# A change to a kernel

A Trainium2 kernel in raw Bass. Each change is traced through the code before it is run; then its result is given, and at the end why.

## The inputs

From the reference program:

~~~python
D_MODEL = 1024
BATCH = 1
SEQ = 256
DEPTH = 2
GRID_W = 64
CTX_LEN = 256
HEAD_DIM = 64
BLOCK = 128
WINDOW = 128
ROPE_BASE = 10000.0
NORM_EPS = 1e-6
NEG_INF = -1e30
N_BRANCH = 4
BRANCH_WIDTH = 256
RW_HEADS = 4
RW_WIDTH = RW_HEADS * HEAD_DIM
RW_DECAY_LORA = 64
RW_AAA_LORA = 64
RW_MV_LORA = 32
RW_GATE_LORA = 128
RW_GN_EPS = 64e-5
SW_HEADS = 4
SW_KV_HEADS = 2
MLA_HEADS = 4
MLA_NOPE = 64
MLA_ROPE = 32
MLA_V = 64
MLA_Q_RANK = 256
MLA_KV_RANK = 128
GA_HEADS = 4
GA_KV_HEADS = 2
D_FF = 3584
N_EXPERTS = 8
TOP_K = 2
D_FF_EXPERT = 3584
MOE_BLOCK = 128
IN_WIDTHS = (4 * RW_WIDTH,
             SW_HEADS * HEAD_DIM, SW_KV_HEADS * HEAD_DIM, SW_KV_HEADS * HEAD_DIM,
             MLA_Q_RANK, MLA_KV_RANK, MLA_ROPE,
             GA_HEADS * HEAD_DIM, GA_KV_HEADS * HEAD_DIM, GA_KV_HEADS * HEAD_DIM,
             N_BRANCH * D_MODEL)
kernel_name = 'hybrid_flow_backbone'
~~~

The reference program's inputs, by name, type and shape:

~~~text
x: float32 [1, 256, 1024]
c: float32 [1, 1024]
ctx: float32 [1, 256, 1024]
c_ctx: float32 [1024]
w_mod: float32 [2, 1024, 6144]
b_mod: float32 [2, 6144]
norm1: float32 [2, 1024]
norm2: float32 [2, 1024]
w_in: float32 [2, 1024, 6560]
w_branch: float32 [2, 4, 256, 1024]
w_out: float32 [2, 1024, 1024]
rw_mu: float32 [2, 2, 1024]
rw_w0: float32 [2, 2, 256]
rw_w1: float32 [2, 2, 256, 64]
rw_w2: float32 [2, 2, 64, 256]
rw_a0: float32 [2, 2, 256]
rw_a1: float32 [2, 2, 256, 64]
rw_a2: float32 [2, 2, 64, 256]
rw_v0: float32 [1, 256]
rw_v1: float32 [1, 256, 32]
rw_v2: float32 [1, 32, 256]
rw_g1: float32 [2, 256, 128]
rw_g2: float32 [2, 128, 256]
rw_k_k: float32 [2, 256]
rw_k_a: float32 [2, 256]
rw_r_k: float32 [2, 256]
rw_ln_w: float32 [2, 256]
rw_ln_b: float32 [2, 256]
sw_sink: float32 [2, 4]
mla_q_norm: float32 [2, 256]
mla_w_uq: float32 [2, 256, 384]
mla_kv_norm: float32 [2, 128]
mla_w_ukv: float32 [2, 128, 512]
ga_q_norm: float32 [2, 64]
ga_k_norm: float32 [2, 64]
ffn_w1: float32 [1, 1024, 3584]
ffn_w3: float32 [1, 1024, 3584]
ffn_w2: float32 [1, 3584, 1024]
moe_router: float32 [1, 1024, 8]
moe_w1: float32 [1, 8, 1024, 3584]
moe_w3: float32 [1, 8, 1024, 3584]
moe_w2: float32 [1, 8, 3584, 1024]
final_norm: float32 [1024]
~~~

## The kernel

This version passes the check below. Parts that the changes do not touch are left out, as marked.

~~~python
import numpy as np
import concourse.bass as bass
from concourse import mybir
from contextlib import ExitStack
P = 128
D = 1024
KD = D // P
CTX = 256
LAT = 256
TOK = CTX + LAT
DEPTH = 2
# ... lines 12 to 18 stand in the diff
CH = 128
NCH = TOK // CH
HD = 64
EXPERTS = 8
FF = 3584
FT = FF // P
# ... lines 25 to 31 stand in the diff
BIG_PLACES = (1, 2)
PLACE_OF_PASS = (3, 1, 4, 2, 5, 6, 7)
LARGEST = BIG_PASSES[0]
LAST_TURN = 2
AGAIN = 5
PASSES = EXPERTS + AGAIN
MOD_UNITS = 6 * D // UC
NEG = -1e30
F32 = mybir.dt.float32
I32 = mybir.dt.int32
F32R = mybir.dt.float32r
VEC = {}
_n = 0
for _name, _w in (("c", 8), ("cc", 8), ("b_mod", 96), ("norm1", 16), ("norm2", 16), ("final", 8), ("mu", 32),
                  ("w0", 8), ("a0", 8), ("v0", 2), ("k_k", 4), ("k_a", 4), ("r_k", 4), ("ln_w", 4), ("ln_b", 4),
                  ("mla_q", 4), ("mla_kv", 2), ("ga_q", 2), ("ga_k", 2), ("sink", 8), ("eps", 1), ("eps_kk", 1),
                  ("eps_gn", 1)):
    VEC[_name] = _n
    _n += _w
NVEC = _n
SM = {}
_n = 0
for _name, _w in (("w1", 256), ("a1", 256), ("g1", 256), ("v1", 64), ("w2", 256), ("a2", 256), ("g2", 256),
                  ("v2", 256), ("uq", 768), ("ukv", 512)):
    SM[_name] = _n
    _n += _w
NSM = _n
CN = {}
_n = 0
for _name, _w in (("ones", 128), ("sel", 4), ("ident", 128), ("heads", 128), ("rot64", 128), ("rot96", 128), ("tri", 128),
                  ("cos64", 256), ("sin64", 256), ("cos96", 256), ("sin96", 256), ("band", 512),
                  ("strict0", 128), ("strict1", 128), ("incl0", 128), ("incl1", 128),
                  ("near0", 64), ("near1", 64), ("far0", 64), ("far1", 64), ("eye64", 64), ("iota", 256), ("lane8", 8), ("sel8", 8), ("place", 7), ("fold", MORE)):
    CN[_name] = _n
    _n += _w
NCN = _n
FIRST_CN = CN["heads"]
PROJ_UNITS, MERGE_UNITS, OUT_UNITS = 10, 20, 4
MIXER_UNITS = PROJ_UNITS + MERGE_UNITS + OUT_UNITS
FFN_IN_UNITS, FFN_OUT_UNITS = 2 * PAIRS, FT // 2
NORM_MOD_COUNT = 5
EARLY_RING = 4
DENSE_UNITS = EARLY_RING + 2 * (MOD_UNITS - 2 * D // UC) + 2 * D // UC - NORM_MOD_COUNT + 2 * MIXER_UNITS + FFN_IN_UNITS + FFN_OUT_UNITS
EARLY_MODS = 2 * D // UC
EARLY_ORDER = [m for pair in range(EARLY_MODS // 2) for m in (pair, EARLY_MODS // 2 + pair)]
NORM_MODS = ([(1, EARLY_MODS + n) for n in range(3)], [(1, EARLY_MODS + 3 + n) for n in range(2)])
NORM_MOD_TILES = ((0, 4, 16), (30, 34))
assert NORM_MOD_COUNT == sum(len(mods) for mods in NORM_MODS)
ATTENTION_MODS = ([(0, m) for m in range(EARLY_MODS, MOD_UNITS)] + [(1, m) for m in range(EARLY_MODS)],
                  [(1, m) for m in range(EARLY_MODS + NORM_MOD_COUNT, MOD_UNITS)])
ATTENTION_IN = [EARLY_RING + PROJ_UNITS]
ATTENTION_IN.append(ATTENTION_IN[0] + len(ATTENTION_MODS[0]) + MERGE_UNITS + OUT_UNITS + FFN_IN_UNITS + FFN_OUT_UNITS
                    + PROJ_UNITS)
MOD_AT = {(0, m): n for n, m in enumerate(EARLY_ORDER[:EARLY_RING])}
for _at, _mods in zip(ATTENTION_IN, ATTENTION_MODS):
    MOD_AT.update({lm: _at + n for n, lm in enumerate(_mods)})
LAYER_UNITS = tuple([at - PROJ_UNITS + u for u in range(PROJ_UNITS)] + [at + len(mods) + u for u in range(rest)]
                    for at, mods, rest in zip(ATTENTION_IN, ATTENTION_MODS,
                                              (MERGE_UNITS + OUT_UNITS + FFN_IN_UNITS + FFN_OUT_UNITS,
                                               MERGE_UNITS + OUT_UNITS)))
assert LAYER_UNITS[1][-1] == DENSE_UNITS - 1
HALVES = [(u, b) for units in LAYER_UNITS for u in units for b in range(2)]
LAYER_END = (2 * len(LAYER_UNITS[0]), len(HALVES))
LAYER_START = (0, LAYER_END[0])
ATT_AT, GATE_AT = 8, 2 * PROJ_UNITS
OUT_AT = GATE_AT + 2 * MERGE_UNITS
FFN_AT = 2 * MIXER_UNITS
DOWN_AT = FFN_AT + 2 * FFN_IN_UNITS
NORM_MOD_AT = DENSE_UNITS + EXPERTS * MOE_UNITS
EARLY_AT = NORM_MOD_AT + NORM_MOD_COUNT
ALL_UNITS = EARLY_AT + EARLY_MODS - EARLY_RING
assert MOE_UNITS % AGAIN_RING == 0 and MOE_UNITS % AHEAD == 0 and AHEAD <= AGAIN_RING <= MOE_RING
NT = 44
R_, K_, V_, Z_ = 8, 10, 12, 14
KK_, G_, KS_, TMP_ = 0, 2, 4, 6
TH_, AH_, GH_, VH_ = 16, 17, 18, 19
LW_, Q_, A_, KDIR_ = 20, 22, 24, 26
HATS_ = 28
Y_, VT_ = 18, 14
BK_, E0_, E1_, D8_, FG_, M_, AR2_ = 6, 20, 21, 23, 24, 36, 40
# ... lines 112 to 120 left out
NSQ, NR = {"n1": 16, "n2": 30, "final": 30}, {"n1": 24, "n2": 38, "final": 38}
# ... lines 122 to 147 left out
def backbone(nc, wstream, small, vecs, consts, router, xin, out, known):
# ... lines 149 to 151 left out
    with ctx:
# ... lines 153 to 157 left out
        spare_units = sb("spare_units", [P, 2, UW])
        ring = sb("ring", [P, RING, UW])
        high_at = nc.sbuf_base
        ring_at = high_at - 4 * RING * UW
# ... lines 162 to 166 left out
        arena = sb("arena", [P, NT, TOK])
# ... lines 168 to 194 left out
        unit_loaded = [sem(f"unit_loaded{i}") for i in range(RING)]
        moe_loaded = [sem(f"moe_loaded{i}") for i in range(MOE_RING)]
# ... lines 197 to 202 left out
        products = sem("products")
        vectors = sem("vectors")
# ... lines 205 to 208 left out
        def done(*step):
            name, value = book.known.get(step, ("products", 1))
            return by_name[name], value
        def T(i, n=1):
            return arena[:, i, :] if n == 1 else arena[:, i:i + n, :]
# ... lines 214 to 217 left out
        def S(name, at=0, n=128):
# ... lines 219 to 251 left out
            return lat if l == DEPTH - 1 else lat + [(0, CTX), (P, CTX)]
        def pairs_of(l):
            return [(br, q, nk, i, hs) for br in range(3) for q, nk in q_blocks(l) for i, hs in enumerate(((0, 3), (1, 2)))]
        def steps_of(l):
            return len(pairs_of(l)) + 3
        def mods_at(l, n):
            twice = max(0, len(ATTENTION_MODS[l]) - len(pairs_of(l)))
            return range(2 * n, 2 * n + 2) if n < twice else range(n + twice, n + twice + 1) if n + twice < len(ATTENTION_MODS[l]) else ()
        def weights_due(l, n):
            return GATE_AT + 2 * (n - len(pairs_of(l)) + 2)
        def gate_tiles_of(l, n):
            per, first = (1, 12) if l == 0 else (2, 8)
            return range(max(0, per * (n - first)), max(0, min(KD, per * (n - first + 1))))
        rope_jobs = [("qc", 0), ("qc", 1), ("qc", 2), ("qc", 3), ("kpe", 0), ("gaq", 0), ("gaq", 1), ("gak", 0),
                     ("swk", 0), ("swq", 0), ("swq", 1)]
        rope_tile = {"swq": SWQ, "swk": SWK, "gaq": GAQ, "gak": GAK, "qc": QC, "kpe": KPE}
        norm_jobs = [("mla_q", [CQ, CQ + 1], 256), ("mla_kv", [CKV], 128), ("ga_q", [GAQ], HD), ("ga_q", [GAQ + 1], HD),
                     ("ga_k", [GAK], HD)]
        norm_bank = (6, 7, 4, 5, 6)
        def lo(l):
            return 0 if l < DEPTH - 1 else CTX
        def key_only(l, name):
            return 0 if name in ("swk", "gak", "kpe", "ga_k", "mla_kv") else lo(l)
        def token_blocks(cols):
            return list(enumerate(range(cols.start, cols.stop, P)))
        def acc_tokens(t):
            return Shifted(acc[:, t, :])
        def attention_products(l):
            q, a = slice(lo(l), TOK), slice(0, TOK)
            return [(CQ, P, q), (CQ + 1, P, q), (CKV, P, a), (KPE, 96, a), (GAQ, P, q), (GAQ + 1, P, q),
                    (GAK, P, a), (SWK, P, a), (SWQ, P, q), (SWQ + 1, P, q)]
        spread = T(KDIR_ + 1).rearrange("p (c n) -> p c n", c=NCH)
        router_w = sb("router_w", [P, KD, 32])
        router_shift = sb("router_shift", [P, KD, EXPERTS])
        shift_logit = sb("shift_logit", [P, EXPERTS])
        logit, pick1, pick2 = sb("logit", [P, 2, 8]), sb("pick1", [P, 2, 8]), sb("pick2", [P, 2, 8])
        picked = sb("picked", [P, 2, 8])
        scan8, gate8, rank8 = sb("scan8", [P, 2, 8]), sb("gate8", [P, 2, 8]), sb("rank8", [P, 2, 8])
        top = sb("top", [P, 2, 2])
        topd = sb("topd", [P, 2])
        pass_rank, pass_gate = sb("pass_rank", [P, 2, PASSES + 1]), sb("pass_gate", [P, 2, PASSES + 1])
        ftm = T(0, 4).rearrange("p a b -> p (a b)").rearrange("p (t d) -> p t d", t=2)
        acc = T(4, 4).rearrange("p a b -> p (a b)").rearrange("p (k t) -> p k t", k=KD)
        def part(name, shape, at):
            return nc.alloc_sbuf_tensor_at(name, shape, F32R, offset=at)
        def tile_at(i):
            return arena_at + 4 * TOK * i
        wh = part("weights_high", [P, 4, HALF], high_at)
        ring_low = part("weights_low", [P, RING, UW], ring_at)
        more = T(25, 12).rearrange("p a b -> p (a b)").rearrange("p (s w) -> p s w", s=3)
        more_low = part("more_weights_low", [P, 3, UW], tile_at(25))
        past_layers, past_tables = vfirst_at, (cn_at + 4 * CN["sin64"] + 127) // 128 * 128
        assert past_tables + 4 * UW <= cn_at + 4 * CN["iota"]
        layers_at = past_layers + 4 * (2 * TOK + NSM - UW)
        layers_unit = nc.alloc_sbuf_tensor_at("layers_unit", [P, UW], F32, offset=layers_at)
        layers_low = part("layers_low", [P, UW], layers_at)
        tables_unit = nc.alloc_sbuf_tensor_at("tables_unit", [P, UW], F32, offset=past_tables)
        spare_low = part("spare_low", [P, 2, UW], spare_at)
        tables_low = part("tables_low", [P, UW], past_tables)
        def split_tiles(name, i, n=KD):
            return part(name, [P, n, TOK], tile_at(i))
        h_low = part("h_low", [P, KD, TOK], hT_at)
        h_parts = {"rwkv": (split_tiles("h_high_rwkv", 28), split_tiles("h_low_rwkv", 36)),
                   "attention": (split_tiles("h_high_attention", 28), split_tiles("h_low_attention", 36)),
                   "gates": (split_tiles("h_high_gates", 8), h_low),
                   "ffn": (split_tiles("h_high_ffn", 30), h_low)}
        y_high = (split_tiles("y_high0", 16, 4), split_tiles("y_high1", 40, 4))
        y_low = split_tiles("y_low", 0)
        m_high, m_low = split_tiles("m_high", 8), split_tiles("m_low", MT)
        hid_high, hid_low = split_tiles("hid_high", 38, 4), split_tiles("hid_low", 0, FT)
        def norm_mod_room(t):
            return T(t, 4).rearrange("p a b -> p (a b)")
        def early_room(i):
            return norm_mod_room(4 * i)
        def early_banks(n):
            return 4 + n % 2, 6 + n % 2
        def norm_mods(part_):
            return list(enumerate(NORM_MODS[part_])), ((5, 6, 7), (1, 2))[part_]
        def slot_memory(s):
            if s < EARLY_SLOTS:
# ... lines 332 to 337 stand in the diff
            return slot_memory((MOE_UNITS * i + q) % MOE_RING if isinstance(i, int) else q % AGAIN_RING)
        def unit_landed(i, q):
            if isinstance(i, int):
# ... lines 341 to 350 stand in the diff
        xh = part("tokens_high", [P, KD, SLOTS], tile_at(8))
        xl = part("tokens_low", [P, KD, SLOTS], tile_at(10))
        gh = part("hidden_high", [P, FT, SLOTS], tile_at(14))
        xs = nc.alloc_sbuf_tensor_at("tokens", [P, KD, SMALL], F32, offset=tile_at(8))
        gs = nc.alloc_sbuf_tensor_at("hidden", [P, FT, SMALL], F32, offset=tile_at(14))
        gl = part("hidden_low", [P, FT, SLOTS], hT_at)
        def order_room(name, shape, at, dt=F32):
            return nc.alloc_sbuf_tensor_at(name, shape, dt, offset=hT_at + 4 * (FT * SLOTS + at))
        over_f = order_room("over_f", [P, PASSES + 2], 0)
        over_i = order_room("over_i", [P, PASSES + 2], 16, I32)
        shift_of = order_room("shift_of", [P, AGAIN + 1], 32)
        count8, place8, room8, more8, until8, since8, left8 = (
            order_room(f"{name}8", [P, EXPERTS], 40 + EXPERTS * n)
            for n, name in enumerate(("count", "place", "room", "more", "until", "since", "left")))
        over8 = order_room("over8", [P, EXPERTS, EXPERTS], 96)
        chosen = order_room("chosen", [P, PASSES, EXPERTS], 160)
        chosen_of = order_room("chosen_of", [P, PASSES, EXPERTS], 272)
        halves_of = (T(10)[0:SMALL, :], T(11)[0:SMALL, :])
        gact = T(12).rearrange("p (a f) -> p a f", a=2)
        ghid = T(13).rearrange("p (a f) -> p a f", a=2)
        ys = part("y_rows_high", [P, D], tile_at(21))
        yl = part("y_rows_low", [P, D], tile_at(41))
        slot_gate = rs[:, 0:1]
        pm = T(23).rearrange("p (g t s) -> p g t s", g=2, t=2)
        ptg = part("slot_rows", [P, LAT], tile_at(24))
        gh2 = nc.alloc_sbuf_tensor_at("more_hidden", [P, FT, MORE], F32, offset=past_layers)
        gact2 = nc.alloc_sbuf_tensor_at("more_gact", [P, 2, 2, MORE], F32, offset=past_layers + 4 * FT * MORE)
        ptg2 = part("more_slot_rows", [P, LAT], past_layers + 4 * (FT + 4) * MORE)
        x2 = nc.alloc_sbuf_tensor_at("more_tokens", [P, KD, MORE], F32, offset=past_layers + 4 * ((FT + 4) * MORE + LAT))
        assert past_layers + 4 * ((FT + 4 + KD) * MORE + LAT) <= layers_at
        halves2 = nc.alloc_sbuf_tensor_at("more_halves", [P, 2, 2 * UC], F32, offset=state_at)
        ys2 = part("more_rows_high", [P, D // 2], hT_at)
        yl2 = part("more_rows_low", [P, D // 2], hT_at + 4 * (D // 2))
        slot_gate2 = rs[:, 1:2]
        pm2 = T(ROWS).rearrange("p (g t s) -> p g t s", g=2, t=2)
        more_products, more_scalars, more_vectors = sem("more_products"), sem("more_scalars"), sem("more_vectors")
        by_name.update({s.name: s for s in (more_products, more_scalars, more_vectors)})
        e_products, e_scalars, e_vectors = sem("e_products"), sem("e_scalars"), sem("e_vectors")
        moe_used = sem("moe_used")
        half_out, half_added = sem("half_out"), sem("half_added")
        by_name.update({s.name: s for s in (e_products, e_scalars, e_vectors, moe_used)})
        def per_pass(s):
            return MOE_UNITS if s is moe_used else book.known.get(("pass", s.name), 1)
        def in_pass(i, *step):
            name, value = book.known.get(step, ("e_products", 1))
            s = by_name[name]
            return s, (i + 1) * per_pass(s) + value
        BOUNDARY = [(name, b) for name in ("y kept", "gathered kept", "gathered low") for b in range(2)] + \
            [(name, q) for name in ("next high", "next low") for q in range(AHEAD - (name == "next low"))]
        def more_bank(p):
            return bank[6 + p % 2 if p else 4]
        def is_small(i):
            return not isinstance(i, int) or i not in BIG_PASSES
        def small_turn(i):
            return PAIRS * (i - (sum(b < i for b in BIG_PASSES) if isinstance(i, int) else len(BIG_PASSES)))
        def pass_end(s, kind):
            mark = ("pass", s.name)
            assert book.known_next.get(mark, book.reached(s)) == book.reached(s), (mark, kind)
            book.known_next[mark] = book.reached(s)
            for step in BOUNDARY:
                name, value = book.marks.get((kind, *step), (None, 0))
                if name == s.name:
                    assert book.known_next.get(step, (name, value)) == (name, value), (step, kind)
                    book.known_next[step] = (name, value)
        block = ctx.enter_context(nc.Block())
        @block.sync
        def _(sp):
            sp.dma_start(vec[:], vecs).then_inc(vec_loaded, 16)
            for k in (0, KD // 2):
                sp.dma_start(xT[:, k:k + KD // 2, :], xin[:, k:k + KD // 2, :]).then_inc(x_loaded, 16)
            for u in range(RING):
                sp.dma_start(ring[:, u, :], wstream[u]).then_inc(unit_loaded[u], 16)
            scratch = {units[0] + u: l for l, units in enumerate(LAYER_UNITS) for u in (5, 6, 7)}
            assert all(u % RING for u in scratch)
            norm_mods_at = {LAYER_UNITS[0][OUT_AT // 2] + RING: (0, done("branch product", 0, 31)),
                            LAYER_UNITS[0][DOWN_AT // 2] + RING: (1, done("w3", 0, FT - 1))}
            early_slots = {DENSE_UNITS - 3 * EARLY_SLOTS + 3 * s: s for s in range(EARLY_SLOTS)}
            for u in range(RING, DENSE_UNITS):
                if u in norm_mods_at:
                    part_, room_free = norm_mods_at[u]
                    sp.wait_ge(*room_free)
                    for i, t in enumerate(NORM_MOD_TILES[part_]):
                        sp.dma_start(norm_mod_room(t), wstream[NORM_MOD_AT + part_ * len(NORM_MODS[0]) + i])\
                            .then_inc(norm_mods_loaded, 16)
                if u in early_slots:
                    s = early_slots[u]
                    sp.wait_ge(*done("branch product", 1, 3))
                    sp.dma_start(moe_slot(0, s)[0], wstream[DENSE_UNITS + s]).then_inc(moe_loaded[s], 16)
                sp.wait_ge(unit_used, u - RING + 1)
                if u in scratch:
                    sp.wait_ge(*done("hats", scratch[u], 1, 1))
                sp.dma_start(ring[:, u % RING, :], wstream[u]).then_inc(unit_loaded[u % RING], 16)
                if u == RING:
                    for i in range(EARLY_MODS - EARLY_RING):
                        sp.dma_start(early_room(i), wstream[EARLY_AT + i]).then_inc(early_mod_loaded[i], 16)
                if u == RING + 1:
                    sp.dma_start(cn[:, FIRST_CN:NCN], consts[:, FIRST_CN:NCN]).then_inc(const_loaded, 16)
                    sp.dma_start(sm[:], small[0]).then_inc(small_loaded, 16)
                    sp.dma_start(router_w[:], router).then_inc(router_loaded, 16)
            for s in range(EARLY_SLOTS, MOE_RING):
                if s < EARLY_SLOTS + RING:
                    sp.wait_ge(unit_used, DENSE_UNITS - RING + 1 + s - EARLY_SLOTS)
                else:
                    sp.wait_ge(*done("root", ("n2", 1)))
                sp.dma_start(moe_slot(0, s)[0], wstream[DENSE_UNITS + s]).then_inc(moe_loaded[s], 16)
            def first_unit(i):
                e = sp.value_load(over_i[0:1, bass.ds(i + 1, 1)], min_val=0, max_val=EXPERTS - 1)
                return sp.snap(e * MOE_UNITS + DENSE_UNITS)
            for i in range(EXPERTS):
                if i == 1:
                    sp.wait_ge(*done("over"))
                first = first_unit(i) if i else DENSE_UNITS
                for q in range(0 if i else MOE_RING, MOE_UNITS):
                    sp.wait_ge(moe_used, (i + 1) * MOE_UNITS + q - MOE_RING + 1)
                    sp.dma_start(moe_slot(i, q)[0], wstream[first + q]).then_inc(unit_landed(i, q)[0], 16)
            sp.wait_ge(*done("over again"))
            again = sp.value_load(over_i[0:1, 0:1], min_val=0, max_val=AGAIN)
            with sp.If(again > 0):
                sp.wait_ge(moe_used, (EXPERTS + 1) * MOE_UNITS)
                with sp.Fori(0, again) as j:
                    first = first_unit(j + EXPERTS)
                    for q in range(MOE_UNITS):
                        sp.wait_ge(moe_used, j * MOE_UNITS + ((EXPERTS + 1) * MOE_UNITS + q - AGAIN_RING + 1))
                        sp.dma_start(moe_slot(j, q)[0], wstream[first + q]).then_inc(again_loaded[q % AGAIN_RING], 16)
            for k in (0, KD // 2):
                sp.wait_ge(*done("final", k + KD // 2 - 1))
                sp.dma_start(out[:, k:k + KD // 2, :], hT[:, k:k + KD // 2, CTX:TOK]).then_inc(out_stored, 16)
            sp.wait_ge(out_stored, 32)
        @block.tensor
        def _(pe):
            def mm(o, lhsT, rhs, first=True, last=True):
                return nc.tensor.matmul(o, lhsT, rhs, start=first, stop=last)
            def unread(n, b, width=LAT):
                for _ in range(n):
                    mm(bank[b][:, 0:width], C("ones"), C("cos64", width) if width == LAT else C("ones", width))
            def three(o, left, right, first, last):
                mm(o, left[0], right[0], first, False)
                mm(o, left[0], right[1], False, False)
                return mm(o, left[1], right[0], False, last)
            half = [0]
            def next_half():
                j = half[0]
                half[0] += 1
                u, cols = half_at(j)
                pe.wait_ge(*done("weights low", j))
                return j, wh[:, j % 4, :], ring_low[:, u % RING, cols]
            def half_done(ins, j, *step):
                u, _ = half_at(j)
                ins.then_inc(*tick(unit_used if j % 2 else products, *step))
                book.same(step, ("used", j))
            def project(o, w, stage, l, cols, width=P):
                high, low = h_parts[stage]
                for k in range(KD):
                    pe.wait_ge(*done("h low", stage, l, k))
                    left = (w[0][:, k * P:k * P + width], w[1][:, k * P:k * P + width])
                    ins = three(o, left, (high[:, k, cols], low[:, k, cols]), k == 0, k == KD - 1)
                return ins
            def mod_row(l, m, b):
                u = MOD_AT[l, m]
                pe.wait_ge(unit_loaded[u % RING], 16 * (u // RING + 1))
                mod_row_of(ring[:, u % RING, :], b).then_inc(*tick(unit_used, "mod row product", l, m))
            def norm_mod_row(part_, i):
                (l, m), b = NORM_MODS[part_][i], norm_mods(part_)[1][i]
                pe.wait_ge(norm_mods_loaded, 16 * (len(NORM_MODS[0]) * (1 + part_) - part_))
                mod_row_of(norm_mod_room(NORM_MOD_TILES[part_][i]), b).then_inc(*tick(products, "mod row product", l, m))
            def norm_mod_turns(part_):
                for i, (l, m) in norm_mods(part_)[0]:
                    mod_turn(l, m, i, norm_mods(part_)[1][i])
            def mod_row_of(w, b):
                for k in range(KD):
                    for c in range(2):
                        g = 2 * (k % 2) + c
                        at = k * UC + c * P
                        ins = mm(bank[b][32 * g:32 * g + 32, 0:P], csil[:, k, :], w[:, at:at + P], k < 2, k >= KD - 2)
                return ins
            def mod_turn(l, m, half, b):
                pe.wait_ge(*done("mod row", l, m))
                mm(bank[b][:, UC:UC + 4], T(ROWS)[:, half * P:(half + 1) * P], C("sel", 4))\
                    .then_inc(*tick(products, "mod product", l, m))
            def early_row(n):
                m, b = EARLY_ORDER[n], early_banks(n)[0]
                if n < EARLY_RING:
                    mod_row(0, m, b)
                else:
# ... lines 535 to 572 left out
            def spread_root(tag, cols, b):
                pe.wait_ge(*done("diagonal", tag))
                mm(bank[b][:, cols], C("ones"), T(NR[tag[0]])[:, cols]).then_inc(*tick(products, "root spread", tag))
# ... lines 576 to 649 left out
            def kk_spread(l):
                pe.wait_ge(*done("kk scale", l))
                pe.wait_ge(*done("spread", l))
                for j in range(2):
                    for c in range(NCH):
                        ins = mm(bank[4 + j][:, c * CH:(c + 1) * CH], spread[:, c, :], T(KDIR_)[:, j * CH:(j + 1) * CH])
                    ins.then_inc(*tick(products, "kk spread", l, j))
# ... lines 657 to 892 left out
            def attention_in(l):
# ... lines 894 to 912 left out
                def norm_sum(n):
                    name, tiles, width = norm_jobs[n]
                    cols = slice(key_only(l, name), TOK)
                    pe.wait_ge(*(done("y root", l, n) if n < 2 else done("k taken", l, n - 2)))
# ... lines 917 to 921 left out
                def q_up(h):
                    pe.wait_ge(*(done("branch a", l, h) if h < 2 else done("prep root", l, h - 2)))
# ... lines 924 to 938 left out
                def rotate(n):
# ... lines 940 to 942 left out
                    elif name in ("gaq", "gak"):
# ... lines 944 to 948 left out
                    else:
                        pe.wait_ge(*(done("prep root", l, n + 1) if n else done("k taken", l, 3)))
# ... lines 951 to 955 left out
                def values(b):
# ... lines 957 to 970 left out
                    elif b == 3:
# ... lines 972 to 1011 left out
            def attention(l):
                pairs, mods = pairs_of(l), ATTENTION_MODS[l]
                def scores(n):
                    br, q, nk, _, hs = pairs[n]
                    if n == 0:
# ... lines 1017 to 1019 left out
                        pe.wait_ge(*done("kpe spread", l, 3))
# ... lines 1021 to 1097 left out
            def merge(l):
# ... lines 1099 to 1151 left out
                mean_square_of_sum(("n2", l), cols, 4)
# ... lines 1153 to 1159 left out
                spread_root(("n2", l), cols, 4)
# ... lines 1161 to 1287 left out
            def expert_pass(i, wide_next=False):
# ... lines 1289 to 1304 left out
                def by_unit(q, factors, low_done, beside=None):
                    low = moe_slot(i, q)[1]
                    high = moe_high(q)
                    pe.wait_ge(*(here("high", q) if q >= AHEAD else before("next high", q)))
# ... lines 1309 to 1319 left out
                def more_ahead(q):
# ... lines 1321 to 1325 left out
                    elif q < MOE_UNITS - 2:
# ... lines 1327 to 1352 left out
                for p in range(PAIRS):
                    for b in range(2):
# ... lines 1355 to 1364 left out
                        if wide:
                            by_unit(q, [(bank[3 + p % 2][:], (xh[:, 4 * b + k, :], xl[:, 4 * b + k, :]),
                                         slice(k * TOK, (k + 1) * TOK), b == 0 and k == 0, b == 1 and k == 3)
                                        for k in range(4)],
                                    here("low", q) if q >= AHEAD - 1 else before("next low", q),
# ... lines 1370 to 1402 left out
                for b in range(2):
                    if b == 0:
                        pe.wait_ge(*here("gates kept"))
                    elif wide:
# ... lines 1407 to 1472 left out
        def _(act):
# ... lines 1474 to 1478 left out
            def root(o, i, scale, eps, *step):
# ... lines 1480 to 1482 left out
            def rms_root(tag, cols, b):
                act.wait_ge(*done("mean square", tag))
                n = len(token_blocks(cols))
                root(token_root[:, 0:n], bank[b][:, 0:2 * n].rearrange("p (t c) -> p t c", c=2)[:, :, 0], 1.0 / D,
                     V("eps"), "root", tag)
            def squares(tag, cols, after, b=0, first_weights=None, begin=KD):
                f(nm[:, 3:4], V("eps"), ACT.Sqrt)
                for k in range(KD):
                    act.wait_ge(*done("residual", *after, k))
                    square(tag, k, cols)
                    if tag[0] == "n2" and k < KD // 2:
# ... lines 1494 to 1496 left out
                if tag == ("n2", 1):
# ... lines 1498 to 1526 left out
            def weights_high(upto):
                while split[0] < upto:
# ... lines 1529 to 1531 left out
                    act.wait_ge(unit_loaded[u % RING], 16 * (u // RING + 1))
                    if j >= 4:
                        act.wait_ge(*done("used", j - 4))
                    f(wh[:, j % 4, :], ring[:, u % RING, cols], ACT.Copy).then_inc(*tick(scalars, "weights high", j))
# ... lines 1536 to 1576 left out
            for l in range(DEPTH):
# ... lines 1578 to 1613 left out
                def second_exps(j, part_):
# ... lines 1615 to 1619 left out
                    elif part_ == 1:
# ... lines 1621 to 1631 left out
                for i, t in enumerate(IN_ORDER):
# ... lines 1633 to 1645 left out
                    if i == 4:
                        act.wait_ge(*done("kk sum", l))
                        root(T(KDIR_)[:, 0:2 * CH], bank[4][:, 0:2 * CH], 1.0, V("eps_kk"), "kk root", l)
                        f(T(KDIR_ + 1).rearrange("p (g n) -> p g n", n=HD),
                          C("ident").rearrange("p (g n) -> p g n", n=16)[:, :, 0:1].to_broadcast([P, 2 * NCH, HD]),
                          ACT.Copy).then_inc(*tick(scalars, "spread", l))
# ... lines 1652 to 1729 left out
                for j in range(2):
                    act.wait_ge(*done("y var", l, j))
                    root(T(Q_ + j)[:, cols], bank[6 + j][:, cols], 1.0 / HD, V("eps_gn"), "y root", l, j)
# ... lines 1733 to 1751 left out
                def norm_root(n):
# ... lines 1753 to 1755 left out
                    root(T(SQ[n])[:, ncols], bank[norm_bank[n]][:, ncols], 1.0 / width, V("eps"), "prep root", l, n)
# ... lines 1757 to 1783 left out
                for h in range(4):
                    act.wait_ge(*done("roped", l, 4))
                    f(T(KC + h)[HD:96, :], T(KPE)[HD:96, :], ACT.Copy).then_inc(*tick(scalars, "kpe spread", l, h))
# ... lines 1787 to 1860 left out
                squares(("n2", l), cols, (l, 1), 4, at + FFN_AT, KD if l else KD // 2)
# ... lines 1862 to 1892 left out
            def expert_pass(i, wide_next=False):
# ... lines 1894 to 1905 left out
                def high(q):
                    if not wide or not AHEAD <= q < MOE_UNITS:
# ... lines 1908 to 1910 left out
                    act.wait_ge(*here("spent", q - AHEAD))
                    f(moe_high(q), moe_slot(i, q)[0], ACT.Copy).then_inc(*tick(e_scalars, kind, "high", q))
                def next_high(q):
# ... lines 1914 to 1917 left out
                    if wide:
                        act.wait_ge(*here("spent", MOE_UNITS + q - AHEAD))
# ... lines 1920 to 1949 left out
                for p in range(PAIRS):
                    if full:
                        more_half(p)
                    high(2 * p + AHEAD)
# ... lines 1954 to 1963 left out
                    high(2 * p + AHEAD + 1)
# ... lines 1965 to 1985 left out
                for q in range(2 * PAIRS + AHEAD, MOE_UNITS):
                    high(q)
                    if q == 2 * PAIRS + AHEAD + LAST_TURN:
                        keep_hidden(PAIRS - 1)
                for q in range(AHEAD):
                    if q == AHEAD - 1:
# ... lines 1992 to 1999 left out
                act.wait_ge(*(here("next high", AHEAD - 1) if wide_next else here("y high", 1)))
# ... lines 2001 to 2019 left out
        def _(dve):
# ... lines 2021 to 2041 left out
            def diagonal(tag, cols):
                n = len(token_blocks(cols))
                dve.wait_ge(*done("root", tag))
# ... lines 2045 to 2092 left out
            def first_scale():
# ... lines 2094 to 2103 left out
                dve.wait_ge(*done("root spread", tag))
# ... lines 2105 to 2130 left out
            def scale_x(tag, cols, l=None, stage=None, beside=None, between=None):
                if tag == ("n2", 1):
# ... lines 2133 to 2138 left out
                if tag == ("n2", 1):
                    logits()
                    pick_largest(0)
                scale = bank[{"n1": 3, "n2": 4}[tag[0]]]
                dve.wait_ge(*done("root spread", tag))
                for k in range(KD + 3 if stage else KD):
# ... lines 2145 to 2148 left out
                    if tag == ("n2", 1):
# ... lines 2150 to 2155 left out
            def weights_low(upto):
                while split[0] < upto:
# ... lines 2158 to 2161 left out
                    step(vx.tensor_tensor(ring_low[:, u % RING, cols], ring[:, u % RING, cols],
                                          wh[:, j % 4, :].bitcast(F32), ALU.subtract), "weights low", j)
# ... lines 2164 to 2175 left out
            def features(l):
                at = LAYER_START[l]
                weights_low(at + 4)
                for i, t in enumerate(IN_ORDER):
# ... lines 2180 to 2194 left out
                    if i == 4:
                        dve.wait_ge(*done("kk root", l))
# ... lines 2197 to 2200 left out
                    if i == 5:
                        own()
                        for j in range(2):
                            dve.wait_ge(*done("kk spread", l, j))
# ... lines 2205 to 2359 left out
            def solve(l, n):
# ... lines 2361 to 2367 left out
                elif n < 4:
# ... lines 2369 to 2381 left out
                elif n < 4:
                    second_hats(l, n - 2)
                elif n >= 6:
# ... lines 2385 to 2402 left out
            def head_norm(l):
# ... lines 2404 to 2413 left out
                for j in range(2):
                    dve.wait_ge(*done("y root", l, j))
# ... lines 2416 to 2426 left out
            def attention_prep(l):
                at, lat = LAYER_START[l] + ATT_AT, slice(CTX, TOK)
                def norm(n):
                    name, tiles, width = norm_jobs[n]
                    cols = slice(key_only(l, name), TOK)
                    dve.wait_ge(*done("prep root", l, n))
# ... lines 2433 to 2529 left out
            def merge(l):
# ... lines 2531 to 2561 left out
                for t in range(KD):
# ... lines 2563 to 2573 left out
                    if t >= 2:
                        add_square(("n2", l), t - 1, cols)
# ... lines 2576 to 2580 left out
            for l in range(DEPTH):
# ... lines 2582 to 2598 left out
                scale_x(("n2", l), slice(lo(l), TOK), l, None if l else "ffn")
# ... lines 2600 to 2738 left out
            def expert_pass(i, wide_next=False):
# ... lines 2740 to 2749 left out
                def low(q):
                    if not wide or not AHEAD <= q < MOE_UNITS:
# ... lines 2752 to 2789 left out
                if wide:
                    dve.wait_ge(*before("next high", AHEAD - 1))
                    if full:
                        dve.wait_ge(*done("more spent", AHEAD - 1))
                    rest(i, AHEAD - 1).then_inc(*tick(e_vectors, kind, "low", AHEAD - 1))
                else:
                    book.leave_out(e_vectors)
                for p in range(PAIRS):
                    low(2 * p + AHEAD)
# ... lines 2799 to 2808 left out
                    low(2 * p + AHEAD + 1)
# ... lines 2810 to 2838 left out
                for q in range(2 * PAIRS + AHEAD, MOE_UNITS):
                    low(q)
                    if q == 2 * PAIRS + AHEAD + LAST_TURN:
                        hidden_low(PAIRS - 1)
                for q in range(AHEAD - 1):
# ... lines 2844 to 2877 left out
            dve.wait_ge(*done("root spread", ("final",)))
# ... lines 2879 to 2882 left out
def layouts(x, ctx, c, c_ctx, w_mod, b_mod, norm1, norm2, w_in, w_branch, w_out, rw_mu, rw_w0, rw_w1, rw_w2,
# ... lines 2884 to 2886 left out
    stream = np.zeros((ALL_UNITS, P, UW), np.float32)
# ... lines 2888 to 2945 left out
    e = stream[n:NORM_MOD_AT].reshape(EXPERTS, MOE_UNITS, P, UW)
# ... lines 2947 to 3058 left out
~~~

## The check

Each version is built for the chip and then run in the instruction-level simulator with its race detector on. The run must end, and the outputs must be finite and agree with the reference within bounds. A version can fail by a data race, a semaphore race, a deadlock, NaN or inf, wrong values, a read of memory that it has not written, or a refusal by the build. The simulator fills memory that was never written with NaN and refuses most reads of bytes that still belong to an earlier tile. The race detector takes semaphore waits and drains, with what follows from them, as order. Queue order serves between TensorE's matmuls and transposes, except in the row-tile case below; on another engine it does not order a compute instruction's write after an earlier compute instruction's read, whatever the distance. It also counts as data races, when nothing orders them, two engines on one PSUM bank and 32-partition quadrant, reads included; two matmuls from different row tiles of one tiling mode into one bank and quadrant; and two Pool instructions in which different Q7 cores both read or both write the same 16 partitions, the cores being counted from each operand's start partition. A wait on an engine's compute instruction covers its earlier compute instructions. Most reads of SBUF or PSUM bytes last written under another tensor's name are refused, padding included.

## Change 1, to the kernel above

~~~diff
--- before.py
+++ after.py
@@ -12,7 +12,7 @@
 UW = 2048
 UC = UW // KD
 RING = 4
-MOE_RING = 11
+MOE_RING = 12
 AGAIN_RING = 7
 EARLY_SLOTS = 4
 HALF = UW // 2
@@ -25,7 +25,7 @@
 PAIRS = FF // UC
 SLOTS = 128
 MOE_UNITS = 3 * PAIRS
-AHEAD = 3
+AHEAD = 2
 SMALL = SLOTS // 2
 MORE = SLOTS // 4
 BIG_PASSES = (2, 4)
@@ -332,6 +332,8 @@
                 return ((spare_units[:, 0, :], spare_low[:, 0, :]), (spare_units[:, 1, :], spare_low[:, 1, :]),
                         (layers_unit[:, :], layers_low[:, :]), (tables_unit[:, :], tables_low[:, :]))[s]
             s -= EARLY_SLOTS
+            if s == RING + 3:
+                return last_unit, last_low[:, :]
             r = (DENSE_UNITS + s) % RING
             return (ring[:, r, :], ring_low[:, r, :]) if s < RING else (more[:, s - RING, :], more_low[:, s - RING, :])
         def moe_slot(i, q):
@@ -341,10 +343,11 @@
                 n = MOE_UNITS * i + q
                 return moe_loaded[n % MOE_RING], 16 * (n // MOE_RING + 1)
             return again_loaded[q % AGAIN_RING], (i - EXPERTS) * (16 * MOE_UNITS // AGAIN_RING) + 16 * (q // AGAIN_RING + 1)
-        more_high = part("more_weights_high", [P, UW], tile_at(37))
+        last_unit = T(37, 4).rearrange("p a b -> p (a b)")
+        last_low = part("last_weights_low", [P, UW], tile_at(37))
         def moe_high(q):
             a = q % AHEAD
-            return more_high[:, :] if a == 2 else wh[:, 2 * a:2 * a + 2, :].rearrange("p a w -> p (a w)")
+            return wh[:, 2 * a:2 * a + 2, :].rearrange("p a w -> p (a w)")
         def half_at(j):
             u, b = HALVES[j]
             return u, slice(b * HALF, (b + 1) * HALF)
~~~

### Trace

1. The diff, in order.
- `MOE_RING` goes from 11 to 12: one more `moe_loaded` semaphore and a new modulus for slots.
- `AHEAD` goes from 3 to 2: rotation of the high parts, `BOUNDARY`, spent waits.
- `slot_memory` gains a case `s == RING + 3` returning `last_unit, last_low`.
- `more_high` at tile 37 is removed. `last_unit = T(37, 4)` and `last_low` take tiles 37 to 40.
- `moe_high` now returns only halves of `wh`.

2. Do the constants survive the builder's asserts? `PAIRS = 3584 // 256 = 14`, so `MOE_UNITS = 42`. 42 % 7 = 0, 42 % 2 = 0 and 2 <= 7 <= 12, so the assert over `AGAIN_RING` and `AHEAD` holds. `ALL_UNITS` does not contain `MOE_RING`. Closed.

3. Does the slot table have twelve places? Slots 0 to 3 are the early rooms. Slots 4 to 7 give s = 0 to 3, ring rows. Slots 8 to 10 give s = 4 to 6, so `more[:, 0..2]`, tiles 25 to 36. Slot 11 gives s = 7 = `RING + 3`, the new case. `T(37, 4)` has 4 x 512 = 2048 columns, equal to `UW`, and `last_low` has the same 8 KiB. It ends at tile 40; `yl` starts at 41. Shapes close.

4. Do the load counts agree? Unit n = 42 i + q uses semaphore n % 12 with target 16 (n // 12 + 1). Pass 0, q = 11: semaphore 11, value 16. q = 23: semaphore 11, value 32. Pass 7, q = 41: n = 335, semaphore 11, value 16 x 28. The sync wait for q = 12 is `moe_used >= 42 + 1`, the release of unit 0, which held that slot. In the repeated passes `q % AGAIN_RING` stays within slots 0 to 6. Closed.

5. Does the two-deep rotation collide? `wh` is `[P, 4, HALF]`; a = 0 takes halves 0 and 1, a = 1 takes 2 and 3. `high(q)` waits on `here("spent", q - AHEAD)`, so q = 2 waits for unit 0 and q = 41 for unit 39, each the previous holder of its half pair. Under `if wide:`, `next_high(q)` would wait on spent 42 + q - 2, units 40 and 41. In `BOUNDARY` the next parts shrink to two next highs and one next low, and `range(AHEAD - 1)` gives that one low. Parts of `more_ahead` and the full paths are left out and remain open.

6. When is slot 11 first written? The sync loop `for s in range(EARLY_SLOTS, MOE_RING)` now reaches s = 11. For s = 4 to 7 it waits on `unit_used`; for s = 8 to 11 it runs `sp.wait_ge(*done("root", ("n2", 1)))`, then `sp.dma_start(moe_slot(0, s)[0], ...)`. The last of these writes all of tiles 37 to 40.

7. Who else uses tiles 37 to 40 then? `NSQ` puts the n2 squares at 30 and `NR` puts n2 at 38. Tile 30 is read for the mean square before the root, so that wait suits tiles 25 to 36. Tile 38 is another matter: `spread_root` runs `pe.wait_ge(*done("diagonal", tag))` and then `mm(bank[b][:, cols], C("ones"), T(NR[tag[0]])[:, cols])`, reading `T(38)[:, 256:512]` for layer 1.

8. Does that read come before the root? `diagonal` starts with `dve.wait_ge(*done("root", tag))`, so the diagonal's step and the PE read both follow the root. Releasing the DMA at the root therefore lets it write tile 38 while VectorE builds the diagonal and TensorE reads it.

9. Could some other wait hold the DMA back? Between the root wait and this `dma_start` stand only the issues of s = 8, 9 and 10 behind the same wait. None names "root spread" or "diagonal". The Trainium skill's DMA page says that an issuing sequencer's waits come before dispatch and that the DMA engines themselves wait on nothing. A slow load may land later, but that is timing, not order. The conflict holds on every schedule.

10. Was the old tenant of tile 37 safe by the same test? It was written by ScalarE as a high part, under other waits that are left out; the new writer has just the root wait, so nothing carries over.

11. Weighing: the new DMA into tiles 37 to 40 is unordered with the PE read of tile 38, and this is met before any expert pass. If the load lands between the diagonal's write and the spread's read, the spread root would also be wrong, but the detector is due to report the unordered accesses first. The left-out parts of the rotation could hold a later fault. The forecast is a data race.

Verdict before the run: it fails with a data race (chance of passing: 4 in 100).

### Result

The version failed with a data race.

~~~text
RaceCondition: Single-core race (core 0)
WRITE(arena) without proper synchronization with prior op READ(arena) which is PE instruction #9909, but this WRITE is only synchronized with PE instructions through #9906. The current op is SDMA packets on HWDGE queue of SP (qSPDynamicHW) engines 0,1,2,3,4,5,6,7,8,9,10,11,12,13,14,15 (#175 on engine 0).
Prior Instruction I-16518 :  PE Matmult wait:S[vectors]>=1449 out=[dt.float32@bank4_set+256:[[512, 128], [1, 256]]] in=[dt.float32@arena_set+19712:[[22528, 128], [1, 256]], dt.float32@cn_set:[[3451, 128], [1, 128]]] start_tensor_calc=True stop_tensor_calc=True tile_size=(128, 128) tile_position=(0, 0)  update:S[products]++1
Current Instruction I-445 :  SP DMACopy wait:S[scalars]>=1065 out=[dt.float32@arena_set+18944:[[22528, 128], [1, 2048]]] in=[dt.float32@wstream_set+41943040:[[2048, 128], [1, 2048]]] queue=qSPDynamicHW mode=Copy oob_is_err=True cce_op=AluOpType.bypass single_packet=False ant_dge_precooked=True  update:S[moe_loaded11]+=16
~~~

## Trying a fix

Step 8 found this fault: the DMA on `moe_loaded11` is slot 11's load, released by `scalars` 1065, and Matmult #9909 is the spread reading tile 38 (19712 = 38 x 512 + 256). Slot 11 needs "root spread"; slots 8 to 10 lie below tile 37.

~~~diff
--- before.py
+++ after.py
@@ -455,5 +455,5 @@
                     sp.wait_ge(unit_used, DENSE_UNITS - RING + 1 + s - EARLY_SLOTS)
                 else:
-                    sp.wait_ge(*done("root", ("n2", 1)))
+                    sp.wait_ge(*done("root spread" if s == MOE_RING - 1 else "root", ("n2", 1)))
                 sp.dma_start(moe_slot(0, s)[0], wstream[DENSE_UNITS + s]).then_inc(moe_loaded[s], 16)
             def first_unit(i):
~~~

The increment sits on the spread matmul itself, which follows the diagonal and the root, so the wait orders the DMA after every printed n2 access to tiles 37 to 40. The spread needs no expert weights, so no wait cycle appears. The remaining risk is a second fault in left-out lines: a table tile inside 38 to 40, or an expert-pass line that assumed three high places. That risk is moderate. Chance of passing: 72 in 100.

The patched version passed the check.

The pass confirms that the wait on "root spread" orders slot 11's load after the matmul that reads tile 38, and no second fault appeared; the patched version was not run on a chip. This cures the fault. It gives up only the overlap of that load with the diagonal and the spread, and keeps `AHEAD = 2` and twelve slots. The named remaining risk was a guess at left-out lines and did not appear.

## Why change 1 failed

The check text decides: between a DMA and a TensorE instruction, only semaphore waits and drains, with what follows from them, give order, and the root comes before the spread's read. Before the change eleven slots ended at tile 36, so no load behind the root wait reached tile 38. On a chip the same order is missing: nothing makes the load wait for the read, so an early load could corrupt the spread root. Whether timing would expose it was not run.

The trace in hindsight. The forecast was right, and by the real cause. Steps 6 to 9 decided it, and they hold on what the message names: the load behind the root wait, and the TensorE read of tile 38 that follows the diagonal.

Step 8's overlap with VectorE building the diagonal rests on left-out lines of `diagonal`; the message names only the TensorE read. Step 7's view that the root wait suits tiles 25 to 36, and step 5's rotation, also leaned on left-out parts. The patched version keeps both and passes, so the check finds no fault in them there.

To carry over. When a ring of prefetch slots grows into scratch tiles, check the new slot's first load against every earlier access, read or write, to each tile it covers. A wait that suited the old slots may come before one of those accesses.
